# A change to a kernel

A Trainium2 kernel in raw Bass. Each change is traced through the code before it is run; then its result is given, and at the end why.

## The inputs

From the reference program:

~~~python
D_MODEL = 2048
BATCH = 1
SEQ = 256
DEPTH = 2
DEC_BATCH = 1
DEC_SEQ = 64
PAST_LEN = 512
CHUNK = 64
QBLOCK = 128
HEAD_DIM = 64
MIX_WIDTH = D_MODEL
GROUP_WIDTH = MIX_WIDTH // 4
A_HEADS = GROUP_WIDTH // HEAD_DIM
A_KV_HEADS = 2
A_WINDOW = 128
A_WIN_CHUNKS = A_WINDOW // CHUNK
B_HEADS = 4
B_QK_DIM = 64
B_V_DIM = GROUP_WIDTH // B_HEADS
C_HEADS = 8
C_Q_RANK = 384
C_KV_RANK = 128
C_NOPE = 64
C_ROPE = 32
C_V_DIM = GROUP_WIDTH // C_HEADS
ROPE_THETA = 10000.0
D_HEADS = 8
D_HEAD_DIM = GROUP_WIDTH // D_HEADS
D_FF = 4 * D_MODEL
PLE_DIM = 256
NORM_EPS = 1e-6
NEG = -1e30
IN_SPLITS = (A_HEADS * HEAD_DIM, A_KV_HEADS * HEAD_DIM, A_KV_HEADS * HEAD_DIM,
             B_HEADS * 2 * B_QK_DIM, B_HEADS * 2 * B_QK_DIM, B_HEADS * B_V_DIM,
             C_Q_RANK, C_KV_RANK, C_ROPE,
             D_HEADS * D_HEAD_DIM, D_HEADS * D_HEAD_DIM, D_HEADS * D_HEAD_DIM, D_HEADS)
IN_WIDTH = sum(IN_SPLITS)
kernel_name = 'hybrid_stream_encoder_step'
~~~

The reference program's inputs, by name, type and shape:

~~~text
x_prompt: float32 [1, 256, 2048]
x_sample: float32 [1, 64, 2048]
p_prompt: float32 [2, 1, 256, 256]
p_sample: float32 [2, 1, 64, 256]
cache_a_k: float32 [2, 1, 128, 2, 64]
cache_a_v: float32 [2, 1, 128, 2, 64]
cache_b_k: float32 [2, 1, 512, 4, 2, 64]
cache_b_v: float32 [2, 1, 512, 4, 128]
cache_c_kv: float32 [2, 1, 512, 128]
cache_c_krope: float32 [2, 1, 512, 32]
cache_d_k: float32 [2, 1, 512, 8, 64]
cache_d_v: float32 [2, 1, 512, 8, 64]
cache_d_logf: float32 [2, 1, 512, 8]
g_mix: float32 [2, 2048]
w_in: float32 [2, 2048, 4392]
a_gq: float32 [2, 64]
a_gk: float32 [2, 64]
a_sinks: float32 [2, 8]
b_gq: float32 [2, 64]
b_gk: float32 [2, 64]
b_lq1: float32 [2, 64]
b_lk1: float32 [2, 64]
b_lq2: float32 [2, 64]
b_lk2: float32 [2, 64]
b_gout: float32 [2, 128]
c_gcq: float32 [2, 384]
c_wq_up: float32 [2, 384, 768]
c_gckv: float32 [2, 128]
c_wkv_up: float32 [2, 128, 1024]
c_gqn: float32 [2, 64]
c_gkn: float32 [2, 64]
c_gqr: float32 [2, 32]
c_gkr: float32 [2, 32]
d_gq: float32 [2, 64]
d_gk: float32 [2, 64]
d_bf: float32 [2, 8]
w_out: float32 [2, 2048, 2048]
g_mlp: float32 [2, 2048]
w_up: float32 [2, 2048, 8192]
w_down: float32 [2, 8192, 2048]
g_ple: float32 [2, 2048]
w_ple: float32 [2, 256, 2048]
w_ple_gate: float32 [2, 2048, 2048]
~~~

## The kernel

This version passes the check below. Parts that the changes do not touch are left out, as marked.

~~~python
import concourse.bass as bass
from concourse import mybir
from contextlib import ExitStack
DM, SEQ, DSEQ, PAST, DEPTH = 2048, 256, 64, 512, 2
TOK = SEQ + DSEQ
CHUNK, WINDOW = 64, 128
HD = 64
ROPE, CQR, CKVR = 32, 384, 128
FF, PLE = 8192, 256
EPS = 1e-6
NEG = -1e30
KB = DM // 128
UK = 2
RING = 4
# ... lines 15 to 24 left out
VOFF, _n = {}, 0
for _name, _w in VECS:
# ... lines 27 to 29 left out
GROUPS = "AABBCCDD"
MAPS = 4
# ... lines 32 to 36 left out
def build(nc, I, O):
# ... lines 38 to 41 left out
    with ctx:
        f32r = mybir.dt.float32r
        top = [nc.sbuf_base + (-nc.sbuf_base) % 64]
        def sb(name, shape, dtype=f32, at=None):
            words = 1
            for n in shape[1:]:
                words *= n
            if at is None:
                at = top[0]
                top[0] += 4 * (words + (-words) % 8)
            return nc.alloc_sbuf_tensor_at(name, shape, dtype, offset=at)
        def sem(name):
            return ctx.enter_context(nc.semaphore(name))
        x = sb("x", [128, KB, TOK])
        at = top[0]
        xg = sb("xg", [128, KB * TOK + 64])
        xhi = sb("xhi", [128, KB, TOK], f32r, at)
        at = top[0]
        hid = sb("hid", [128, KB, TOK])
        hhi = sb("hhi", [128, KB, TOK], f32r, at)
        ring = sb("ring", [128, RING, 1024])
# ... lines 63 to 67 left out
        arena = sb("arena", [128, KB * TOK])
        proj_bd = arena[:, 0:3 * 1536].rearrange("p (t n) -> p t n", t=3)
        plout = arena[:, :].rearrange("p (b n) -> p b n", b=KB)
# ... lines 71 to 88 left out
        at = top[0]
        proj_ac = sb("proj_ac", [128, 3, 768], at=at)
# ... lines 91 to 105 left out
        end, top[0] = top[0], region
        cqT_pad = cqT[:, 3 * TOK:]
        whi = sb("whi", [128, RING, 1024], f32r)
# ... lines 109 to 115 stand in the diff
        ps = ctx.enter_context(nc.psum_tensor("ps", [128, 8, 512], f32))
        psf = ps[:, :, :].rearrange("p b n -> p (b n)")
        ident = table[:, T_ID:T_ID + 128]
# ... lines 119 to 124 left out
            w = dict(VECS)[name]
            return vec[:, VOFF[name]:VOFF[name] + w]
        raw_loaded = [sem(f"raw_loaded{i}") for i in range(RING)]
# ... lines 128 to 133 stand in the diff
        hi_ready = sem("hi_ready")
        lo_ready = sem("lo_ready")
        acc_ready = sem("acc_ready")
# ... lines 137 to 142 left out
        proj_copied = sem("proj_copied")
# ... lines 144 to 186 left out
        pad_cleared = sem("pad_cleared")
        cleared = sem("cleared")
        pe_passed = sem("pe_passed")
# ... lines 190 to 197 stand in the diff
        SLOPE_A = [2.0 ** -(h + 1) for h in range(8)]
        SLOPE_B = [2.0 ** -(2 * (h + 1)) for h in range(4)]
        WIN = {"A": [(0, 8, 2, 512, 0), (1, 4, 4, 256, 512)],
               "B": [(2, 8, 2, 512, 0), (3, 8, 2, 512, 512), (4, 8, 2, 512, 1024)],
               "C": [(5, 8, 2, 512, 0), (6, 2, 16, 40, 512)],
               "D": [(7, 8, 2, 512, 0), (8, 8, 2, 512, 512), (9, 8, 2, 512, 1024)]}
        CHUNK_AT = {c[0]: c for cs in WIN.values() for c in cs}
# ... lines 205 to 223 stand in the diff
                    AT[_j, _place], _todo = _todo[:_n], _todo[_n:]
# ... lines 225 to 232 stand in the diff
        N_NORM = len(NORM)
        PREP = {}
        for j, g in enumerate(GROUPS):
# ... lines 236 to 247 left out
        KEXTENT = {"A": HD, "B": HD, "C": CEXT, "D": DEXT}
# ... lines 249 to 263 left out
        def kdT(j):
            return kT[0:KEXTENT[GROUPS[j]], :, :]
# ... lines 266 to 273 left out
        def query_src(j, m, t):
            g, hh = GROUPS[j], j % 2
# ... lines 276 to 278 left out
        def new_key_src(j, m, t):
            g, hh = GROUPS[j], j % 2
            if g == "A":
                return proj(g)[:, t, 512 + hh * HD:512 + (hh + 1) * HD]
            if g == "B":
                return proj(g)[:, t, 512 + hh * 256 + m * HD:512 + hh * 256 + (m + 1) * HD]
            return kext_of(g)[:, (5, 6, 4)[t], m, :]
        def cached_key_src(j, m, t):
            g = GROUPS[j]
            return kcache[:, t, m * HD:(m + 1) * HD] if g in "AB" else kext_of(g)[:, t, m, :]
        def values(j, col, w, t):
            g, hh = GROUPS[j], j % 2
# ... lines 291 to 299 left out
        def _(sp):
            def load(l, q4, u, dst_cols, src, tail=False):
                s = u % RING
                if tail:
                    sp.wait_ge(lo_ready, l * TAIL + 4 * q4 + u + 1 - TAIL0 - RING)
                else:
                    sp.wait_ge(unit_used, l * UNITS + 4 * q4 + u + 1)
                dst = ring[:, s, 0:dst_cols]
# ... lines 308 to 318 stand in the diff
            sp.dma_start(arena[0:DSEQ, 0:DM], I["x_sample"][0, :, :]).then_inc(x_loaded, 16)
            with sp.Fori(0, DEPTH) as l:
                for i, (no, u) in enumerate(STREAM):
                    if no == "lat":
                        hh, part = u // 3, u % 3
                        c0 = hh * 384 + part * 192
                        src = (I["c_wq_up"][l, :, c0:c0 + 192].rearrange("(a p) n -> p a n", p=128) if part < 2
# ... lines 326 to 331 stand in the diff
                    if ncol == 40:
# ... lines 333 to 351 stand in the diff
                             hid[:, :, :].rearrange("p a b -> p (a b)")[:, tile * DM:(tile + 1) * DM]).then_inc(x_loaded, 16)
            sp.wait_ge(y_copied, 12)
            sp.dma_start(O["y_sample"][0, :, :], arena[0:DSEQ, 0:DM]).then_inc(x_loaded, 16)
            sp.wait_ge(x_loaded, 96)
# ... lines 356 to 358 left out
        def _(pool):
            def hold(s, value):
                pool.wait_ge(s, value)
                pool.sem_inc(pool_passed, 1)
            pool.dma_start(table[:, :], I["table"]).then_inc(table_loaded, 16)
            pool.sem_inc(proj_free, 1)
            for t, val in ((ones[:, :], 1.0), (eps[:, :], EPS), (xg[:, KB * TOK:], 0.0),
# ... lines 366 to 368 left out
            with pool.Fori(0, DEPTH) as l:
                hold(job_out, l * 8 + 1)
                with nc.allow_non_contiguous_dma("feature-major gains"):
                    pool.dma_start(gains[:, 0, :], I["g_mix"][l, :].rearrange("(a p) -> p a", p=128)).then_inc(mix_loaded, 16)
                hold(half_free, l * CHUNKS + 2)
                nc.gpsimd.memset(cqT_pad, 0.0).then_inc(pad_cleared, 1)
                for name, w in VECS:
                    src = I[name][l, :] if name != "lam_init" else I["lam_init"][l, :]
                    pool.dma_start(vec[:, VOFF[name]:VOFF[name] + w], src.partition_broadcast(128)).then_inc(vec_loaded, 16)
                with nc.allow_non_contiguous_dma("feature-major gains"):
                    for i, name in enumerate(("g_mlp", "g_ple")):
                        pool.dma_start(gains[:, 1 + i, :], I[name][l, :].rearrange("(a p) -> p a", p=128)).then_inc(vec_loaded, 16)
                pool.dma_start(flog[:, 0:4, :], I["cache_d_logf"][l, 0, :, :].rearrange("(t p) h -> p t h", p=128))\
                    .then_inc(fc_loaded, 16)
                def loads(j):
                    g, hh = GROUPS[j], j % 2
                    if j:
                        hold(prep_full, l * N_PREP + prep_no(j - 1, len(PREP[j - 1])))
                    if g == "A":
                        pool.dma_start(kcache[:, 3, 0:HD], I["cache_a_k"][l, 0, :, hh, :]).then_inc(kc_loaded, 16)
                    elif g in "BD":
                        src = (I["cache_b_k"][l, 0].rearrange("(t p) h c d -> p t (h c d)", p=128) if g == "B"
                               else I["cache_d_k"][l, 0].rearrange("(t p) h d -> p t (h d)", p=128))
                        pool.dma_start(kcache[:, :, :], src[:, :, hh * 256:(hh + 1) * 256]).then_inc(kc_loaded, 16)
                    elif hh == 0:
                        pool.dma_start(kcache[:, :, 0:CKVR], I["cache_c_kv"][l, 0].rearrange("(t p) d -> p t d", p=128))\
                            .then_inc(kc_loaded, 16)
                        pool.dma_start(kcache[:, :, CKVR:CKVR + ROPE],
                                       I["cache_c_krope"][l, 0].rearrange("(t p) d -> p t d", p=128)).then_inc(kc_loaded, 16)
                    hold(job_out, l * 8 + j + 1)
                    if g == "A":
                        pool.dma_start(vtok[:, 3, 0:HD], I["cache_a_v"][l, 0, :, hh, :]).then_inc(vc_loaded, 16)
# ... lines 401 to 445 left out
                pool.dma_start(otmp[:, 0:2, :], I["p_prompt"][l, 0].rearrange("(t p) n -> p t n", p=128)).then_inc(ple_loaded, 16)
                pool.dma_start(otmp[0:DSEQ, 2, :], I["p_sample"][l, 0]).then_inc(ple_loaded, 16)
                with pool.Fori(0, TAIL // RING) as u4:
                    for s in range(RING):
                        hold(hi_ready, l * TAIL + RING * u4 + s + 1)
                        nc.gpsimd.tensor_tensor(wlo[:, s, :], ring[:, s, :], whi[:, s, :].bitcast(f32), ALU.subtract)\
# ... lines 452 to 457 left out
        def _(pe):
            mm = nc.tensor.matmul
            def hold(s, value):
                pe.wait_ge(s, value)
                pe.sem_inc(pe_passed, 1)
            def unit(l, n):
                hold(raw_loaded[n % RING], 16 * (l * SLOT + n // RING + 1))
                return ring[:, n % RING, :]
            def tail_unit(l, q4, u):
                hold(lo_ready, l * TAIL + 4 * q4 + u + 1 - TAIL0)
                return [w[:, u % RING, :].rearrange("p (a n) -> p a n", a=UK) for w in (whi, wlo)]
            def product(out, w, k, m, x2, start, stop):
                (hi, lo), (xh, xl), cols = w, x2, slice(m * 128, (m + 1) * 128)
# ... lines 471 to 481 stand in the diff
                        if m == 3 and u == 0 and before_last:
                            before_last()
                        for k in range(nk):
                            last = product(ps[:, 4 * half + m, 0:TOK], w, k, m, src(u * nk + k),
                                           u == 0 and k == 0, u == units - 1 and k == nk - 1)
                        if u == units - 1 and m < 3:
                            last.then_inc(bank_full, 1)
                    last.then_inc(unit_used, 1)
            def x_block(k):
                return xhi[:, k, :], xlo[:, k, :]
            def hid_block(k):
                return hhi[:, k, :], hlo[:, k, :]
            def rms_feature(l, p, half):
                hold(acc_ready, l * 3 + p + 1)
# ... lines 496 to 502 stand in the diff
                    if no == 0:
                        hold(gained, l * KB + min(KB, (u + 1) * nk + 1))
                w, out = ring[:, POS[no, u] % RING, :], ps[:, chunk_bank(no) + t, :]
                if ncol == 40:
                    n = (ROPE, 8)[u]
                    wv, out, blocks, o = w[:, 0:KB * n].rearrange("p (a n) -> p a n", a=KB), out[:, ROPE * u:ROPE * u + n], KB, 0
                else:
                    wv, out, blocks, o = w[:, 0:nk * ncol].rearrange("p (a n) -> p a n", a=nk), out[:, 0:ncol], KB, u * nk
                for k in range(nk):
                    at = (o + k) * TOK + t * 128
                    last = mm(out, xg[:, at:at + 128], wv[:, k, :], start=(o + k == 0), stop=(o + k == blocks - 1))
                if t == 2:
# ... lines 515 to 523 stand in the diff
                g = GROUPS[j] if j != "lat" else None
                for i, (what, m) in enumerate(PREP[j]):
                    b = i % 4
# ... lines 527 to 544 left out
            def latents(l, j):
# ... lines 546 to 552 left out
                w = [unit(l, POS["lat", 3 * hh + i])[:, 0:576].rearrange("p (a n) -> p a n", a=3) for i in range(2)]
                for t in range(3):
                    for i in range(2):
                        for k in range(3):
                            last = mm(ps[:, t, i * 192:(i + 1) * 192], cqT[:, k * TOK + t * 128:k * TOK + t * 128 + 128],
# ... lines 558 to 560 left out
                    else:
                        last.then_inc(unit_used, 2)
                wk = unit(l, POS["lat", 3 * hh + 2])[:, 0:512]
# ... lines 564 to 574 left out
                last.then_inc(unit_used, 1)
            def score_map(l, q):
# ... lines 577 to 579 left out
                k0, ns = PAST - cached_keys(g), samples(g)
# ... lines 581 to 583 left out
                n0 = min(ns, 512)
# ... lines 585 to 660 left out
            for k in range(KB):
# ... lines 662 to 664 left out
                tr(ps[:, k % 8, 128:256], hflat[:, DM + k * 128:DM + (k + 1) * 128])
                tr(ps[:, k % 8, 256:TOK], arena[0:DSEQ, k * 128:(k + 1) * 128]).then_inc(x_full, 1)
            pe.sem_inc(unit_used, RING)
            with pe.Fori(0, DEPTH) as l:
                hold(half_free, l * CHUNKS + 2)
                for no, u, t in pieces("A"):
                    w_in_piece(l, no, u, t)
                    if (no, u, t) == (0, 7, 2):
                        hold(acc_ready, l * 3 + 1)
                        for tile in range(3):
                            last = mm(ps[:, 3, tile:tile + 1], acc[:, tile * 128:(tile + 1) * 128], ones[:, 0:1],
                                      start=True, stop=True)
                        last.then_inc(rms_summed, 1)
                for j, g in enumerate(GROUPS):
                    if j:
                        hold(hid_copied, l * 16 + 2 * j)
                    if j == 4:
# ... lines 682 to 684 left out
                        prep(l, "lat")
# ... lines 686 to 688 left out
                    if j == 6:
                        hold(flog_ready, l + 1)
                        hold(fc_loaded, 16 * (l + 1))
                        for tiles in ([0, 1, 2, 3, 4], [5, 6]):
                            for n, t in enumerate(tiles):
                                rows = DSEQ if t == 4 else 128
                                for e in tiles[:n]:
                                    mm(ps[:, 0, t * 8:(t + 1) * 8], ones[:, :], flog[:, e, :], start=(e == tiles[0]), stop=False)
                                last = mm(ps[:, 0, t * 8:(t + 1) * 8], tri[0:rows, :], flog[0:rows, t, :], start=(n == 0), stop=True)
                        last.then_inc(fcum_full, 1)
                    fill(l, j, "prep")
                    if g in "AB":
                        hold(kc_loaded, 16 * (l * KC[-1] + KC[j]))
                        hold(group_ready, l * 4 + "ABCD".index(g) + 1)
                    else:
                        hold(ext_ready, l * 4 + j - 3)
# ... lines 705 to 718 stand in the diff
                            rms_feature(l, 1, 1)
                    for c in range(4):
                        gemm_chunk(l, 35 + 16 * g + 2 * c, c % 2, 8 + 8 * g + c, hid_block,
                                   before_unit=(lambda u: hold(hid_ready, l * 64 + g * 16 + 2 * u + 2)) if c == 0 else None)
# ... lines 723 to 729 left out
                for c in range(4):
                    hold(half_free, l * CHUNKS + 36 + c + 1)
                    w = tail_unit(l, 91, c)
                    for m in range(4):
                        for k in range(2):
                            last = product(ps[:, 4 * (c % 2) + m, 0:TOK], w, k, m, (pleh[:, k, :], plel[:, k, :]),
                                           k == 0, k == 1)
# ... lines 737 to 743 stand in the diff
                        rms_feature(l, 2, 1)
            hold(half_free, DEPTH * CHUNKS + 2)
            for i in range(12):
# ... lines 747 to 753 left out
        def norm_views(name):
# ... lines 755 to 757 left out
            if name == "C":
                return [(proj_ac[:, :, a:a + w].rearrange("p t (h d) -> p t h d", d=w), 3, 1, w, 3 * i)
                        for i, (a, w) in enumerate(((0, CQR), (CQR, CKVR), (512, ROPE)))]
# ... lines 761 to 764 left out
        def sq_views(name):
            out, at = [], 0
            for _, t, h, w, _ in norm_views(name):
                out.append(sq[:, at:at + t * h * w].rearrange("p (t h d) -> p t h d", t=t, h=h))
                at += t * h * w
            return out
        def prep_target(j, what, m, b):
# ... lines 772 to 777 left out
            K = KEXTENT[GROUPS[j]]
# ... lines 779 to 782 left out
            k0 = PAST - cached_keys(GROUPS[j])
            return kT[0:K, m, k0:PAST], ps[0:K, b, k0:PAST]
# ... lines 785 to 787 left out
        def _(act):
            A = nc.scalar.activation
# ... lines 790 to 793 left out
            def upper_halves(l, n):
                for s in range(RING):
                    act.wait_ge(raw_loaded[s], 16 * (l * SLOT + n + 1))
                    act.wait_ge(unit_used, l * UNITS + RING * n + s + 1)
                    A(whi[:, s, :], ring[:, s, :], ACT.Copy).then_inc(hi_ready, 1)
# ... lines 799 to 802 left out
            def rms_root(l, n, src, dst):
                act.wait_ge(rms_summed, l * N_RMS + n + 1)
                A(dst, src, ACT.Sqrt, bias=eps[:, 0:1], scale=1.0 / DM).then_inc(rms_ready, 1)
# ... lines 806 to 818 left out
            def prep(l, j):
# ... lines 820 to 839 left out
            def attention(l, j):
# ... lines 841 to 857 left out
                for fb in range(2):
                    act.wait_ge(oT_full, l * 16 + 2 * j + fb + 1)
                    A(hid[:, 2 * j + fb, :], ps[:, 4 - fb, 0:TOK], ACT.Copy).then_inc(hid_copied, 1)
            act.wait_ge(cleared, 1)
            with act.Fori(0, DEPTH) as l:
# ... lines 863 to 865 left out
                act.wait_ge(proj_copied, l * N_WIN + 2)
                norm(l, "A")
                for j, g in enumerate(GROUPS):
                    if j == 2:
                        act.wait_ge(lam_in, l + 1)
                        A(lam[:, 2:4], lam[:, 0:2], ACT.Exp).then_inc(lam_exp, 1)
                        act.wait_ge(proj_copied, l * N_WIN + 5)
                        norm(l, "B")
                    if j == 4:
                        act.wait_ge(proj_copied, l * N_WIN + 7)
# ... lines 876 to 880 left out
                        prep(l, "lat")
                    if g == "C":
                        hh = j - 4
                        for i in range(0, 7, 2):
                            if i < 6:
                                act.wait_ge(lat_full, l * 16 + 8 * hh + 2 + i + 1)
                            else:
                                act.wait_ge(unit_used, l * UNITS + POS["lat", 3 * hh + 2] + 1 + RING)
# ... lines 889 to 895 left out
                    if j == 6:
                        act.wait_ge(proj_copied, l * N_WIN + 10)
# ... lines 898 to 905 stand in the diff
                    rms_root(l, 1 + g, ps[:, 7, 0:TOK], rroot[:, :])
                    with act.Fori(3, 16) as i:
                        upper_halves(l, 27 + 16 * g + i)
                for i in range(9):
                    upper_halves(l, 91 + i)
# ... lines 911 to 917 left out
        def _(dve):
# ... lines 919 to 921 left out
            def done(ins):
                count[0] += 1
                ins.then_inc(step, 1)
                dve.wait_ge(step, here[0] + count[0])
# ... lines 926 to 928 left out
            def add(out, a, b):
                return V.tensor_tensor(out, a, b, ALU.add)
            def squares_pass(l, chunks):
                dve.wait_ge(half_free, l * CHUNKS + 2 + chunks)
                done(mul(hid[:, :, :], x[:, :, :], x[:, :, :]))
                V.tensor_reduce(acc[:, 0:TOK], hid[:, :, :].rearrange("p b t -> p t b"), X, ALU.add).then_inc(acc_ready, 1)
            def gain_split(l, p, chunks):
                dve.wait_ge(half_free, l * CHUNKS + 2 + chunks)
                for b in range(0, KB, 2):
                    for i in range(2):
                        last = V.tensor_scalar(xhi[:, b + i, :], x[:, b + i, :], gains[:, p, b + i:b + i + 1], None, ALU.mult)
                    done(last)
                    for i in range(2):
                        V.scalar_tensor_tensor(out=xlo[:, b + i, :], in0=x[:, b + i, :], scalar=gains[:, p, b + i:b + i + 1],
                                               in1=xhi[:, b + i, :].bitcast(f32), op0=ALU.mult, op1=ALU.subtract)\
                            .then_inc(split_ready, 1)
            def copy_chunk(l, no):
                _, units, nk, ncol, c0 = CHUNK_AT[no]
                g = [g for g in "ABCD" if CHUNK_AT[no] in WIN[g]][0]
                if no == WIN[g][0][0]:
                    dve.wait_ge(proj_free, l * 4 + {"A": 1, "B": 1, "C": 2, "D": 3}[g])
                for t in range(3):
                    if t < 2:
                        dve.wait_ge(proj_full, l * 2 * N_WIN + 2 * no + t + 1)
                    else:
                        dve.wait_ge(unit_used, l * UNITS + POS[no, units - 1] + 1 + RING)
                    if no == 0 and t == 0:
                        dve.wait_ge(rms_ready, l * N_RMS + 1)
                        done(V.reciprocal(rtok[:, :], rroot[:, 0:3]))
                    last = V.tensor_scalar(proj(g)[:, t, c0:c0 + ncol], ps[:, chunk_bank(no) + t, 0:ncol],
                                           rtok[:, t:t + 1], None, ALU.mult)
                last.then_inc(proj_copied, 1)
            def filled(l, j, place):
# ... lines 962 to 967 stand in the diff
                for (_, t, h, w, o), s in zip(norm_views(name), sq_views(name)):
                    last = V.tensor_reduce(ssq[:, o:o + t * h], s, X, ALU.add)
# ... lines 970 to 972 left out
                done(V.reciprocal(rstd[:, 0:tot], root[:, 0:tot]))
# ... lines 974 to 976 left out
                done(last)
# ... lines 978 to 981 left out
            def rope(x1, x2, c, s, a, b):
                mul(a, x2, s)
                done(mul(b, x1, s))
                mul(x1, x1, c)
                done(mul(x2, x2, c))
                V.tensor_tensor(x1, x1, a, ALU.subtract)
                return add(x2, x2, b)
            def prep(l, j):
# ... lines 990 to 994 left out
            def bias_and_max(l, j, maps):
                g, hh = GROUPS[j], j % 2
                for m in maps:
# ... lines 998 to 1000 left out
                    if g in "AB":
                        slope = (SLOPE_A[hh * 4 + m] if g == "A" else SLOPE_B[hh * 2 + m // 2]) / scale_of(g)
                        nd = T_NDA if g == "A" else T_NDB
                        for n, lo, hi, c in ((DSEQ, 0, ns, T_NDS + 576 - ns), (128, 576, 704, nd + 128), (128, 704, 960, nd)):
                            last = V.scalar_tensor_tensor(out=S[0:n, lo:hi], in0=table[0:n, c:c + hi - lo], scalar=slope,
                                                          in1=S[0:n, lo:hi], op0=ALU.mult, op1=ALU.add)
                        done(last)
# ... lines 1008 to 1016 left out
                    if g == "A":
                        sink = v("a_sinks")[:, q:q + 1].broadcast_to([128, 3])
                        done(V.tensor_tensor(mx[:, q, :], mx[:, q, :], sink, ALU.max))
                        V.tensor_tensor(es[:, q, :], sink, mx[:, q, :], ALU.subtract).then_inc(sink_ready, 1)
                    V.tensor_scalar(sm[:, q, :], mx[:, q, :], -scale_of(g), None, ALU.mult).then_inc(shift_ready, 1)
            def attention(l, j):
# ... lines 1023 to 1026 left out
                for i, it in enumerate(its):
# ... lines 1028 to 1032 left out
                    if g == "A":
                        done(add(sums[:, q, :], sums[:, q, :], es[:, q, :]))
                    done(V.reciprocal(rinv[:, q:q + len(maps), :], sums[:, q:q + len(maps), :]))
                    if g == "B":
                        done(V.tensor_scalar(rinv[:, q + 1, :], rinv[:, q + 1, :], lam[:, 5:6], None, ALU.mult))
                        P0, P1 = prob[:, q % 4, :], prob[:, q % 4 + 1, :]
                        spans = ((0, 576, DSEQ), (576, 704, 128), (704, 960, 128))
                        for t, (lo, hi, n) in enumerate(spans):
                            last = V.tensor_scalar(P1[0:n, lo:hi], P1[0:n, lo:hi], rinv[0:n, q + 1, t:t + 1], None, ALU.mult)
                        done(last)
                        for t, (lo, hi, n) in enumerate(spans):
                            last = V.scalar_tensor_tensor(out=P0[0:n, lo:hi], in0=P0[0:n, lo:hi], scalar=rinv[0:n, q, t:t + 1],
                                                          in1=P1[0:n, lo:hi], op0=ALU.mult, op1=ALU.subtract)
# ... lines 1046 to 1056 left out
                    if g == "B":
# ... lines 1058 to 1060 left out
                    if g == "B" or it != its[-1]:
                        last.then_inc(out_copied, 1)
                    else:
                        done(last)
                        V.tensor_copy(otmp[:, 0, 0:1], otok[:, 0, 0:1]).then_inc(out_copied, 1)
                    filled(l, j, f"V{i}")
                if g == "B":
# ... lines 1068 to 1071 left out
                filled(l, j, "out")
            def block_done(l, n0, no, m, units=8):
                if m < 3:
# ... lines 1075 to 1083 stand in the diff
                last.then_inc(half_free, 1)
            V.memset(ps[:, :, :], 0.0).then_inc(x_copied, 1)
            dve.sem_inc(job_out, 1)
            dve.wait_ge(cleared, 1)
            for k in range(KB):
                dve.wait_ge(x_full, k + 1)
                last = V.tensor_copy(x[:, k, :], ps[:, k % 8, 0:TOK])
                if k < KB - 1:
# ... lines 1092 to 1094 left out
            with dve.Fori(0, DEPTH) as l:
# ... lines 1096 to 1104 left out
                done(mul(otmp[:, 0, HD:2 * HD], v("b_lq2"), v("b_lk2")))
                V.tensor_reduce(lam[:, 0:2], otmp[:, 0, 0:2 * HD].rearrange("p (a d) -> p a d", a=2), X, ALU.add)\
# ... lines 1107 to 1110 left out
                for j, g in enumerate(GROUPS):
                    if j == 2:
                        dve.wait_ge(lam_exp, l + 1)
                        done(V.tensor_tensor(lam[:, 4:5], lam[:, 2:3], lam[:, 3:4], ALU.subtract))
                        done(add(lam[:, 5:6], lam[:, 4:5], vec[:, VOFF["lam_init"]:VOFF["lam_init"] + 1]))
                        norm(l, "B")
                        gain(heads("B", 0, 512), v("b_gq"), 3, 8, HD)
                        gain(heads("B", 512, 1024), v("b_gk"), 3, 8, HD).then_inc(group_ready, 1)
                    if j == 4:
# ... lines 1120 to 1122 left out
                        done(mul(proj_ac[:, :, 512:544], proj_ac[:, :, 512:544],
# ... lines 1124 to 1134 left out
                        V.tensor_scalar(d, u, 1.0, 1e-30, ALU.subtract, ALU.add).then_inc(fz_ready, 1)
# ... lines 1136 to 1148 left out
                    if g == "C":
                        hh = j - 4
                        for t in range(3):
                            if t < 2:
                                dve.wait_ge(lat_full, l * 16 + 8 * hh + t + 1)
                            else:
                                dve.wait_ge(unit_used, l * UNITS + POS["lat", 3 * hh + 1] + 1 + RING)
# ... lines 1156 to 1180 left out
                    if j == 6:
                        norm(l, "D")
                        gain(heads("D", 0, 512), v("d_gq"), 3, 8, HD)
                        gain(heads("D", 512, 1024), v("d_gk"), 3, 8, HD).then_inc(group_ready, 1)
                        dve.wait_ge(group_ready, 4 * l + 4)
                        dve.wait_ge(fcum_full, l + 1)
                        done(V.tensor_copy(fcum[:, :, :], ps[:, 0, 0:56].rearrange("p (t h) -> p t h", t=7)))
                    if g == "D":
                        hh = j % 2
                        K, Q = kext_of("D"), qext_of("D")
# ... lines 1191 to 1193 left out
                        sel = slice(hh * 4, hh * 4 + 4)
                        V.tensor_copy(K[:, 0:4, :, 0:HD], kcache[:, :, :].rearrange("p t (m d) -> p t m d", m=MAPS))
                        nk = proj_bd[:, :, 512 + hh * 256:768 + hh * 256].rearrange("p t (m d) -> p t m d", m=MAPS)
                        nq = proj_bd[:, :, hh * 256:(hh + 1) * 256].rearrange("p t (m d) -> p t m d", m=MAPS)
                        V.tensor_copy(K[:, 4:5, :, 0:HD], nk[:, 2:3, :, :])
                        V.tensor_copy(K[:, 5:7, :, 0:HD], nk[:, 0:2, :, :])
# ... lines 1200 to 1205 left out
                            .then_inc(ext_ready, 1)
                    prep(l, j)
                    filled(l, j, "prep")
# ... lines 1209 to 1221 stand in the diff
                with dve.Fori(0, FG) as g:
                    here[0] = l * STEPS + g * UP_STEPS
                    at0 = count[0]
                    dve.wait_ge(rms_ready, l * N_RMS + g + 2)
                    V.reciprocal(rfeat[:, :], rroot[:, :]).then_inc(inv_ready, 1)
# ... lines 1227 to 1233 stand in the diff
                                done(ins)
                            else:
                                ins.then_inc(half_free, 1)
                                dve.wait_ge(half_free, l * CHUNKS + 2 + 4 + 8 * g + c + 1)
                            mul(hhi[:, 4 * c + m, :], t0[:, m % 2, :], t0[:, m % 2, :])
                            done(mul(t1[:, m % 2, :], t0[:, m % 2, :], t0[:, m % 2, :]))
                            V.tensor_tensor(hlo[:, 4 * c + m, :], t1[:, m % 2, :], hhi[:, 4 * c + m, :].bitcast(f32),
# ... lines 1241 to 1247 stand in the diff
                done(V.tensor_copy(pleh[:, :, :], ps[:, 4:6, 0:TOK]))
                V.tensor_tensor(plel[:, :, :], ps[:, 4:6, 0:TOK], pleh[:, :, :].bitcast(f32), ALU.subtract)\
                    .then_inc(pleT_copied, 1)
# ... lines 1251 to 1257 stand in the diff
                dve.wait_ge(rms_ready, l * N_RMS + N_RMS)
                V.reciprocal(rfeat[:, :], rroot[:, :]).then_inc(inv_ready, 1)
                dve.wait_ge(inv_ready, (l + 1) * (FG + 1))
                def finish(b):
                    dve.wait_ge(sig_ready, l * 16 + b + 1)
                    done(mul(plout[:, b, :], t1[:, b % 2, :], plout[:, b, :]))
                    last = add(x[:, b, :], x[:, b, :], plout[:, b, :])
                    if b % 4 == 3:
                        last.then_inc(half_free, 1)
                for b in range(KB):
# ... lines 1268 to 1274 stand in the diff
                finish(KB - 1)
                V.memset(lam[:, 7:8], 0.0).then_inc(step, STEPS - count[0])
                dve.wait_ge(half_free, (l + 1) * CHUNKS + 2)
            hflat = hid[:, :, :].rearrange("p a b -> p (a b)")
            for i in range(12):
# ... lines 1280 to 1282 left out
                dst = hflat[:, t * DM + q * 512:t * DM + (q + 1) * 512] if t < 2 else arena[0:DSEQ, q * 512:(q + 1) * 512]
                V.tensor_copy(dst, ps[0:n, i % 8, :]).then_inc(y_copied, 1)
OUTS = [("y_prompt", (1, SEQ, DM)), ("y_sample", (1, DSEQ, DM)),
# ... lines 1286 to 1293 left out
def constants():
# ... lines 1295 to 1308 left out
    half = ROPE // 2
    inv = np.float32(10000.0) ** (-np.arange(half, dtype=np.float32) / np.float32(half))
    for tile, first in enumerate((0, 128, PAST)):
        ang = ((first + p).astype(np.float32)[:, None] * inv).astype(np.float32)
# ... lines 1313 to 1316 left out
def kernel(**inputs):
# ... lines 1318 to 1321 left out
    arrays, I, O = {}, {}, {}
    for name, a in {**inputs, **constants()}.items():
        a = np.ascontiguousarray(a)
        arrays[f"in_{name}"] = a
        I[name] = nc.dram_tensor(f"in_{name}", a.shape, mybir.dt.from_np(a.dtype), kind="ExternalInput").ap()
    for name, shape in OUTS:
        O[name] = nc.dram_tensor(f"out_{name}", shape, mybir.dt.float32, kind="ExternalOutput").ap()
# ... lines 1329 to 1331 left out
~~~

## The check

Each version is built for the chip and then run in the instruction-level simulator with its race detector on. The run must end, and the outputs must be finite and agree with the reference within bounds. A version can fail by a data race, a semaphore race, a deadlock, NaN or inf, wrong values, a read of memory that it has not written, or a refusal by the build. The simulator fills memory that was never written with NaN and refuses most reads of bytes that still belong to an earlier tile.

## Change 1, to the kernel above

~~~diff
--- before.py
+++ after.py
@@ -109,7 +109,7 @@
         wlo = sb("wlo", [128, RING, 1024], f32r)
         at = top[0]
         xlo = sb("xlo", [128, KB, TOK], f32r)
-        htmp = sb("htmp", [128, 2, 4, TOK], f32r, at)
+        htmp = sb("htmp", [128, 4, TOK], f32r, at)
         hlo = sb("hlo", [128, KB, TOK], f32r)
         assert max(end, top[0]) <= nc.sbuf_usable_end
         sq = prob[:, :, :].rearrange("p a b -> p (a b)")
@@ -128,6 +128,8 @@
         unit_used = sem("unit_used")
         bank_full = sem("bank_full")
         half_free = sem("half_free")
+        wout_full = sem("wout_full")
+        wout_added = sem("wout_added")
         hid_ready = sem("hid_ready")
         gained = sem("gained")
         split_ready = sem("split_ready")
@@ -190,8 +192,9 @@
         pool_passed = sem("pool_passed")
         step = sem("dve_step")
         block = ctx.enter_context(nc.Block())
-        UNITS, TAIL0 = 400, 76
+        UNITS, TAIL0 = 400, 100
         TAIL = UNITS - TAIL0
+        MLP0 = TAIL0 + 8
         SLOT = UNITS // RING
         CHUNKS = 44
         N_RMS = 2 + FG
@@ -205,19 +208,22 @@
         N_WIN = len(CHUNK_AT)
         FILL = {0: {"prep": 6, "copied": 1, "T0": 7, "V0": 1, "T1": 9, "V1": 1, "T2": 7, "V2": 1, "T3": 6, "V3": 1},
                 1: {"prep": 3, "copied": 1, "T0": 4, "V0": 1, "T1": 6, "V1": 1, "T2": 6, "V2": 1, "T3": 6, "V3": 1, "out": 2},
-                2: {"prep": 8, "copied": 1, "T0": 3, "V0": 1, "T1": 3, "V1": 1, "out": 1},
-                3: {"prep": 1, "copied": 1, "T0": 4, "V0": 1, "T1": 2, "V1": 1, "out": 2},
+                2: {"prep": 8, "copied": 1, "T0": 8, "V0": 1, "T1": 6, "V1": 2, "out": 4},
                 4: {"norm": 6, "lat": 9, "copied": 1, "T0": 4, "V0": 1, "T1": 3, "V1": 1, "T2": 4, "V2": 1, "T3": 4,
                     "V3": 1, "out": 1},
                 5: {"lat": 9, "copied": 1, "T0": 2, "V0": 1, "T1": 6, "V1": 1, "T2": 6, "V2": 1, "T3": 6,
                     "V3": 1, "out": 2}}
+        OUT_K = [(0, 4), (4, 12)]
+        OUT_FILL = {3: {"prep": 3, "copied": 1, "T0": 3, "V0": 1, "T1": 3, "V1": 2, "out": 3},
+                    6: {"prep": 3, "T0": 1, "V0": 1, "T1": 1, "T2": 1, "V2": 1, "T3": 1},
+                    7: {"prep": 1, "T0": 1, "V0": 1, "T1": 1, "T2": 1, "V2": 1, "T3": 1}}
         def pieces(g):
             return [(no, u, t) for no, units, _, _, _ in WIN[g] for u in range(units) for t in range(3)]
         AT = {}
         STREAM = [(no, u) for no, u, t in pieces("A") if t == 0]
         for _g, _next in ("AB", "BC", "CD"):
             _todo = pieces(_next)
-            for _j in [j for j, g in enumerate(GROUPS) if g == _g]:
+            for _j in [j for j, g in enumerate(GROUPS) if g == _g and j in FILL]:
                 for _place, _n in FILL[_j].items():
                     if _place == "lat":
                         STREAM += [("lat", 3 * (_j - 4) + i) for i in range(3)]
@@ -225,8 +231,21 @@
                     STREAM += [(no, u) for no, u, t in AT[_j, _place] if t == 0]
                     assert all(x[0] == y[0] for x, y in zip(AT[_j, _place], AT[_j, _place][1:]))
             assert not _todo
+            if _g == "B":
+                STREAM += [("out0", i) for i in range(KB // 2)]
+        STREAM += [("out1", i) for i in range(KB)]
+        OUT_AT = {}
+        for _round, _jobs in enumerate(((3,), (6, 7))):
+            _n = 0
+            for _j in _jobs:
+                for _place, _w in OUT_FILL[_j].items():
+                    OUT_AT[_j, _place] = [(_round, _n + i) for i in range(_w)]
+                    _n += _w
+            assert _n == KB
         assert len(STREAM) == TAIL0
         POS = {unit: i for i, unit in enumerate(STREAM)}
+        def out_bank(b):
+            return 5 + b % 3
         def chunk_bank(no):
             return 0 if no == 1 else 5
         NORM = {n: i for i, n in enumerate(["A", "B", "O2", "O3", "C", "L4", "L5", "D"])}
@@ -308,11 +327,10 @@
                 if len(src.shape) == 3:
                     dst = dst.rearrange("p (a n) -> p a n", a=src.shape[1])
                 sp.dma_start(dst, src).then_inc(raw_loaded[s], 16)
-            def chunk(l, q4, w, rows, cols, ncol, kb, tail=False):
+            def chunk(l, q4, w, rows, cols, ncol, kb):
                 for u in range(KB // kb):
                     src = w[l, bass.ds(rows + u * kb * 128, kb * 128), bass.ds(cols, ncol)]
-                    load(l, q4, u, kb * ncol, src.rearrange("(a p) n -> p a n", p=128),
-                         tail and u >= RING if tail == "first" else tail)
+                    load(l, q4, u, kb * ncol, src.rearrange("(a p) n -> p a n", p=128), True)
             for tile in range(2):
                 sp.dma_start(hid[:, :, :].rearrange("p a b -> p (a b)")[:, tile * DM:(tile + 1) * DM],
                              I["x_prompt"][0, tile * 128:(tile + 1) * 128, :]).then_inc(x_loaded, 16)
@@ -326,6 +344,11 @@
                                else I["c_wkv_up"][l, :, hh * 512:(hh + 1) * 512])
                         load(l, i // RING, i % RING, (576, 576, 512)[part], src)
                         continue
+                    if no in ("out0", "out1"):
+                        (k0, k1), n = OUT_K[int(no[3])], (256, 128)[int(no[3])]
+                        load(l, i // RING, i % RING, (k1 - k0) * n,
+                             I["w_out"][l, k0 * 128:k1 * 128, u * n:(u + 1) * n].rearrange("(a p) n -> p a n", p=128))
+                        continue
                     _, _, nk, ncol, c0 = CHUNK_AT[no]
                     first = {"A": W_A, "B": W_B, "C": W_CL, "D": W_D}[[g for g in WIN if CHUNK_AT[no] in WIN[g]][0]]
                     cols, rows = (first + c0, ncol), (u * nk * 128, nk * 128)
@@ -333,19 +356,22 @@
                         cols, rows = ((W_CR, ROPE), (W_F, 8))[u], (0, DM)
                     src = I["w_in"][l, rows[0]:rows[0] + rows[1], cols[0]:cols[0] + cols[1]]
                     load(l, i // RING, i % RING, nk * cols[1], src.rearrange("(a p) n -> p a n", p=128))
-                chunk(l, 19, I["w_out"], 0, 0, 512, 2, "first")
-                with sp.Fori(1, 4) as c:
-                    chunk(l, 19 + 2 * c, I["w_out"], 0, 512 * c, 512, 2, True)
+                for c in range(4):
+                    for u in range(2):
+                        n, k = 2 * c + u, OUT_K[1][1] + 2 * u
+                        load(l, (TAIL0 + n) // RING, n % RING, 1024,
+                             I["w_out"][l, k * 128:(k + 2) * 128, 512 * c:512 * (c + 1)].rearrange("(a p) n -> p a n", p=128),
+                             n >= RING)
                 with sp.Fori(0, FG) as g:
                     with sp.Fori(0, 4) as c:
-                        chunk(l, 27 + 16 * g + 2 * c, I["w_up"], 0, DM * g + 512 * c, 512, 2, True)
+                        chunk(l, 27 + 16 * g + 2 * c, I["w_up"], 0, DM * g + 512 * c, 512, 2)
                     with sp.Fori(0, 4) as c:
-                        chunk(l, 35 + 16 * g + 2 * c, I["w_down"], DM * g, 512 * c, 512, 2, True)
+                        chunk(l, 35 + 16 * g + 2 * c, I["w_down"], DM * g, 512 * c, 512, 2)
                 for c in range(4):
                     load(l, 91, c, 1024, I["w_ple"][l, :, 512 * c:512 * (c + 1)].rearrange("(a p) n -> p a n", p=128),
                          True)
                 with sp.Fori(0, 4) as c:
-                    chunk(l, 92 + 2 * c, I["w_ple_gate"], 0, 512 * c, 512, 2, True)
+                    chunk(l, 92 + 2 * c, I["w_ple_gate"], 0, 512 * c, 512, 2)
             for tile in range(2):
                 sp.wait_ge(y_copied, 4 * (tile + 1))
                 sp.dma_start(O["y_prompt"][0, tile * 128:(tile + 1) * 128, :],
@@ -471,11 +497,11 @@
                 mm(out, lo[:, k, cols], xh, start=start, stop=False)
                 mm(out, hi[:, k, cols], xl, start=False, stop=False)
                 return mm(out, hi[:, k, cols], xh, start=False, stop=stop)
-            def gemm_chunk(l, q4, half, chunk_no, src, before_unit=None, before_last=None):
-                units, nk = KB // UK, UK
+            def gemm_chunk(l, q4, half, chunk_no, src, before_unit=None, before_last=None, units=KB // UK, first=0):
+                nk = UK
                 hold(half_free, l * CHUNKS + chunk_no + 1)
                 for u in range(units):
-                    w = tail_unit(l, q4, u)
+                    w = tail_unit(l, q4, first + u)
                     if before_unit:
                         before_unit(u)
                     for m in range(4):
@@ -496,7 +522,9 @@
                 mm(ps[:, 4 * half + 3, 0:TOK], ones[:, :], acc[:, 0:TOK], start=True, stop=True).then_inc(rms_summed, 1)
             def w_in_piece(l, no, u, t):
                 _, units, nk, ncol, _ = CHUNK_AT[no]
-                if (u, t) == (0, 0) and no > 1:
+                if (u, t) == (0, 0) and no == WIN["D"][0][0]:
+                    hold(wout_added, l * 2 * KB + KB)
+                elif (u, t) == (0, 0) and no > 1:
                     hold(proj_copied, l * N_WIN + (1 if no == 2 else no))
                 if t == 0:
                     unit(l, POS[no, u])
@@ -515,9 +543,26 @@
                     last.then_inc(unit_used, 1)
                 elif u == units - 1:
                     last.then_inc(proj_full, 1)
+            def w_out_block(l, r, b):
+                if b < 3:
+                    hold(proj_copied, l * N_WIN + (7, 10)[r])
+                else:
+                    hold(wout_added, l * 2 * KB + r * KB + b - 2)
+                k0, k1 = OUT_K[r]
+                per_unit = (2, 1)[r]
+                at = POS[f"out{r}", b // per_unit]
+                if b % per_unit == 0:
+                    unit(l, at)
+                w = ring[:, at % RING, :].rearrange("p (a n) -> p a n", a=k1 - k0)
+                c = b % per_unit * 128
+                for k in range(k0, k1):
+                    last = mm(ps[:, out_bank(b), 0:TOK], w[:, k - k0, c:c + 128], hid[:, k, :], start=(k == k0), stop=(k == k1 - 1))
+                last.then_inc(unit_used if b % per_unit == per_unit - 1 else wout_full, 1)
             def fill(l, j, place):
                 for no, u, t in AT.get((j, place), []):
                     w_in_piece(l, no, u, t)
+                for r, b in OUT_AT.get((j, place), []):
+                    w_out_block(l, r, b)
             def tr(out, in_):
                 return nc.tensor.transpose(out, in_, ident[0:in_.shape[0], 0:in_.shape[0]])
             def prep(l, j):
@@ -705,14 +750,14 @@
                     prep(l, j)
                     attention(l, j)
                 hold(hid_copied, (l + 1) * 16)
-                with pe.Fori(0, 2) as c2:
-                    for h in range(2):
-                        gemm_chunk(l, 19 + 4 * c2 + 2 * h, h, c2 * 2 + h, hid_block,
-                                   before_unit=lambda u: hold(split_ready, l * 48 + 2 * u + 2))
+                hold(wout_added, (l + 1) * 2 * KB)
+                for c in range(4):
+                    gemm_chunk(l, TAIL0 // RING, c % 2, c, lambda k: hid_block(OUT_K[1][1] + k), units=2, first=2 * c,
+                               before_unit=(lambda u: hold(split_ready, l * 36 + 4)) if c == 0 else None)
                 with pe.Fori(0, FG) as g:
                     for c in range(4):
                         gemm_chunk(l, 27 + 16 * g + 2 * c, c % 2, 4 + 8 * g + c, x_block,
-                                   before_unit=(lambda u: hold(split_ready, l * 48 + 16 + 2 * u + 2)) if c == 0 else None,
+                                   before_unit=(lambda u: hold(split_ready, l * 36 + 4 + 2 * u + 2)) if c == 0 else None,
                                    before_last=(lambda: hold(rms_ready, l * N_RMS + g + 2)) if c == 1 else None)
                         if c == 0:
                             hold(half_free, l * CHUNKS + 8 * g + 6)
@@ -737,7 +782,7 @@
                         last.then_inc(bank_full if m < 3 else unit_used, 1)
                 for c in range(4):
                     gemm_chunk(l, 92 + 2 * c, c % 2, 40 + c, x_block,
-                               before_unit=(lambda u: hold(split_ready, l * 48 + 32 + 2 * u + 2)) if c == 0 else None,
+                               before_unit=(lambda u: hold(split_ready, l * 36 + 20 + 2 * u + 2)) if c == 0 else None,
                                before_last=(lambda: hold(rms_ready, l * N_RMS + N_RMS)) if c == 1 else None)
                     if c == 0:
                         hold(half_free, l * CHUNKS + 42)
@@ -898,8 +943,8 @@
                         norm(l, "D")
                     prep(l, j)
                     attention(l, j)
-                with act.Fori(0, 8) as i:
-                    upper_halves(l, 19 + i)
+                for i in range(2):
+                    upper_halves(l, TAIL0 // RING + i)
                 with act.Fori(0, FG) as g:
                     with act.Fori(0, 3) as i:
                         upper_halves(l, 27 + 16 * g + i)
@@ -962,6 +1007,12 @@
                 for no, u, t in AT.get((j, place), []):
                     if t == 2 and u == CHUNK_AT[no][1] - 1:
                         copy_chunk(l, no)
+                for r, b in OUT_AT.get((j, place), []):
+                    if r == 0 and b % 2 == 0:
+                        dve.wait_ge(wout_full, l * KB // 2 + b // 2 + 1)
+                    else:
+                        dve.wait_ge(unit_used, l * UNITS + POS[f"out{r}", b // (2, 1)[r]] + 1 + RING)
+                    add(x[:, b, :], ps[:, out_bank(b), 0:TOK], x[:, b, :]).then_inc(wout_added, 1)
             def norm(l, name):
                 n = l * N_NORM + NORM[name] + 1
                 dve.wait_ge(sq_ready, n)
@@ -1075,9 +1126,9 @@
                     dve.wait_ge(bank_full, l * 3 * CHUNKS + 3 * no + m + 1)
                 else:
                     dve.wait_ge(unit_used, l * UNITS + n0 + units + RING)
-            def add_chunk(l, n0, no, half, blk):
+            def add_chunk(l, n0, no, half, blk, units=8):
                 for m in range(4):
-                    block_done(l, n0, no, m)
+                    block_done(l, n0, no, m, units)
                     d = x[:, blk + m, :] if isinstance(blk, int) else x[:, bass.ds(blk + m, 1), :]
                     s = ps[:, 4 * half + m, 0:TOK] if isinstance(blk, int) else ps[:, 4 * half + m:4 * half + m + 1, 0:TOK]
                     last = add(d, s, d)
@@ -1209,13 +1260,12 @@
                     attention(l, j)
                 assert count[0] < STEPS - 40
                 dve.wait_ge(hid_copied, (l + 1) * 16)
-                for b in range(0, KB, 4):
-                    done(V.tensor_copy(htmp[:, b // 4 % 2, :, :], hid[:, b:b + 4, :]))
-                    done(V.tensor_tensor(hlo[:, b:b + 4, :], hid[:, b:b + 4, :], htmp[:, b // 4 % 2, :, :].bitcast(f32), ALU.subtract))
-                    V.tensor_copy(hhi[:, b:b + 4, :], htmp[:, b // 4 % 2, :, :].bitcast(f32)).then_inc(split_ready, 4)
-                with dve.Fori(0, 2) as c2:
-                    for h in range(2):
-                        add_chunk(l, TAIL0 + 16 * c2 + 8 * h, c2 * 2 + h, h, c2 * 8 + h * 4)
+                own = slice(OUT_K[1][1], KB)
+                done(V.tensor_copy(htmp[:, :, :], hid[:, own, :]))
+                done(V.tensor_tensor(hlo[:, own, :], hid[:, own, :], htmp[:, :, :].bitcast(f32), ALU.subtract))
+                V.tensor_copy(hhi[:, own, :], htmp[:, :, :].bitcast(f32)).then_inc(split_ready, 4)
+                for c in range(4):
+                    add_chunk(l, TAIL0 + 2 * c, c, c % 2, 4 * c, units=2)
                 gain_split(l, 1, 4)
                 squares_pass(l, 4)
                 UP_STEPS = 2 * KB - 4
@@ -1227,7 +1277,7 @@
                     dve.wait_ge(inv_ready, l * (FG + 1) + g + 1)
                     for c in range(4):
                         for m in range(4):
-                            block_done(l, TAIL0 + 32 + 64 * g + 8 * c, 4 + 8 * g + c, m)
+                            block_done(l, MLP0 + 64 * g + 8 * c, 4 + 8 * g + c, m)
                             ins = V.scalar_tensor_tensor(out=t0[:, m % 2, :], in0=ps[:, 4 * (c % 2) + m, 0:TOK], scalar=0.0,
                                                          in1=rfeat[:, :], op0=ALU.max, op1=ALU.mult)
                             if m < 3:
@@ -1241,7 +1291,7 @@
                                             ALU.subtract).then_inc(hid_ready, 1)
                     assert count[0] - at0 == UP_STEPS
                     for c in range(4):
-                        add_chunk(l, TAIL0 + 64 + 64 * g + 8 * c, 8 + 8 * g + c, c % 2, 4 * c)
+                        add_chunk(l, MLP0 + 32 + 64 * g + 8 * c, 8 + 8 * g + c, c % 2, 4 * c)
                 here[0] = l * STEPS
                 count[0] += (FG - 1) * UP_STEPS
                 dve.wait_ge(pleT_full, l + 1)
@@ -1251,7 +1301,7 @@
                 gain_split(l, 2, 4 + 8 * FG)
                 for c in range(4):
                     for m in range(4):
-                        block_done(l, TAIL0 + 288 + c, 36 + c, m, 1)
+                        block_done(l, MLP0 + 256 + c, 36 + c, m, 1)
                         last = V.tensor_copy(plout[:, 4 * c + m, :], ps[:, 4 * (c % 2) + m, 0:TOK])
                     last.then_inc(half_free, 1)
                 squares_pass(l, 4 + 8 * FG)
@@ -1268,7 +1318,7 @@
                     c, m = b // 4, b % 4
                     if b and m == 0:
                         finish(b - 1)
-                    block_done(l, TAIL0 + 292 + 8 * c, 40 + c, m)
+                    block_done(l, MLP0 + 260 + 8 * c, 40 + c, m)
                     mul(t0[:, b % 2, :], ps[:, 4 * (c % 2) + m, 0:TOK], rfeat[:, :]).then_inc(sig_in, 1)
                     if m:
                         finish(b - 1)
~~~

### Trace

1. Inventory, in diff order.
- `htmp` loses its double buffer.
- Semaphores `wout_full` and `wout_added` are new.
- `TAIL0` goes from 76 to 100, and `MLP0` is new.
- `FILL` is repacked, with job 3 removed. `OUT_K`, `OUT_FILL`, `OUT_AT`, units `out0`/`out1` and `out_bank` (PSUM banks 5 to 7) are new.
- SP gets the new loads, and `chunk` loses its `tail` argument.
- `gemm_chunk` gets `units` and `first`.
- The hold of chunk 7 in `w_in_piece` changes.
- `w_out_block` and the calls in `fill` and `filled` are new.
- The tail w_out covers K blocks 12 to 15 only, so `split_ready` goes from 48 to 36 per layer.
- ACT runs two `upper_halves` for w_out, and the DVE's later unit bases are written from `MLP0`.

2. Stream lengths. A has 8+4, B 24, C 8+2, D 24, lat 6: 76. Adding 8 `out0` and 16 `out1` gives 100 = `TAIL0`. The tail has 8 for w_out, 4·64 for the MLP, 4 for ple and 32 for the gate: 300 = 400−100. `MLP0` = 108 = 4·27, 108+256 = 364 = 4·91, and 368 = 4·92. All bases agree.

3. Fill sums. B needs 72: job 0 gives 40 and job 1 gives 32. C needs 30: job 2 gives 8+1+8+1+6+2+4 = 30. D needs 72: 36+36. Chunk 5 has 24 pieces and ends exactly at T1 (8+1+8+1+6), so the one-chunk-per-place assert holds. OUT round 0: 3+1+3+1+3+2+3 = 16. Round 1: 9+7 = 16.

4. Does the stream order equal the PE's order? `out0` is appended after job 2's pieces and consumed in job 3, before the lat and D units of job 4. `out1` comes after all D units and is consumed in jobs 6 and 7. A two-block unit may straddle places, but nothing else is consumed in job 3 between its halves. The order matches.

5. Loads. `out0` is 4 K blocks by 256 columns and `out1` is 8 by 128: 1024 words each, one ring slot. The generic wait `unit_used >= l*UNITS + i + 1` with the initial `RING` fits, since each unit increments once: `out0` at its odd block, `out1` at each block. For the tail, n = 0..7 uses q4 = (100+n)//4 and slot n%4. The first four wait on `unit_used`; n = 4 waits for `lo_ready >= l*300 + 1`, which is the Pool's read of slot 0. Nothing overwrites an unread slot.

6. Are the hid blocks there when read? Round 0 reads k = 0..3 in job 3, after `hold(hid_copied, l*16+2*j)` with 6. Round 1 reads 4..11 in job 6 after 12. ACT writes `2*j+fb`, so both are covered. After ACT's copies the DVE overwrites only blocks 12..15 before the tail. `squares_pass` overwrites the whole of `hid` after the DVE has itself waited for every out unit and the tail chunks.

7. Banks 5 to 7. Block 0 of round 0 holds `proj_copied` 7, so all C copies are out. Block b ≥ 3 holds `wout_added` b−2, the add of b−3, which used the same bank. Chunk 7 now holds `wout_added` l*32+16, so all round 0 adds are done; that also implies the dropped `proj_copied` 7. Round 1 holds `proj_copied` 10. The tail holds `(l+1)*32` before reusing the banks. Every reuse in these hunks has its wait.

8. Can those holds deadlock? The DVE adds a place's blocks after that place, so a place with more than three blocks would wait on itself. The largest is 3. Job 3: prep 0–2, copied 3, T0 4–6 (block 6 needs block 3), V0 7, T1 8–10 (10 needs 7), V1 11–12, out 13–15 (15 needs 12). Rounds in jobs 6 and 7 have mostly one block each; block 8 needs 5 and block 15 needs 12. No cycle follows from these counts. Whether the DVE calls `filled(l, j, "copied")` and each T place is in omitted lines; the visible calls are prep, V{i} and out, and chunk ends in T places require T calls.

9. Counts on the DVE's wait. In round 0 an even block waits `wout_full >= l*8 + b//2 + 1`, written `l * KB // 2`, where `l` is a loop register value. Does `//` work on it? The product comes first, so the value is 0 or 8, exact. The other printed waits only multiply `l`; support for the operator is not shown. Odd blocks wait for `unit_used` POS+1+RING, with their own unit. Increments per layer are 8 on `wout_full` and 32 on `wout_added`, all from one engine each.

10. `add(x[:, b, :], ps..., x...)` has one PSUM input, legal for VectorE. Two adds to one x block are separated by many completion waits (`done`) in the attention. Do earlier readers of x conflict? The producer of `xg` is ordered through `gained`, the PE's chunk 0 and the DVE's waits. The residual moves no earlier than job 3, so the current layer's norm is unaffected.

11. Tail arithmetic. `hid_block(12 + k)` with k = 0..3 meets weight rows `(12+2u)*128`, columns 512c, and x blocks 4c+m. `tail_unit(l, 25, 2c+u)` waits `lo_ready` 2c+u+1 and takes slot (2c+u)%4. `block_done` for m = 3 waits TAIL0+2c+2+RING. Together the three K ranges 0–4, 4–12 and 12–16 cover w_out once.

12. Split and `htmp`. `split_ready` gets 4+16+16 = 36, and the holds use +4, +4+2u+2 and +20+2u+2. `htmp` aliases `xlo`, but `gain_split` waits for `half_free`, after the PE held the `hhi` copy. The hi copy over `hid` follows two `done`s. ACT's n = 25, 26 then 27.. gives 75 rounds, as `TAIL // RING`.

13. The C copy moves from job 3 to job 2 T1 and waits `proj_free` 2. If the Pool raised it only after job 2 the PE would hang. Those lines are omitted, but D's copy already sits at the same place of job 4, with value 3.

14. Weighing: no printed line fails. The riskiest new access is the reuse of banks 5 to 7 between out blocks, closed by `hold(wout_added, l * 2 * KB + r * KB + b - 2)`. The remaining doubt is the omitted `filled` calls and the floor division on `l`. The forecast is a pass.

Verdict before the run: it passes the check (chance of passing: 77 in 100).

### Result

The version passed the check.

## Why change 1 passed

A near version deadlocked:

~~~text
DeadlockException: Deadlock detected!
simulate(): machine quiescent with 7 timeline(s) still parked — deadlock:
  Core 0: PE waits for DVE, DVE waits for PE.
  The program has branches, so an instruction said to be still to come may never run.
  Core 0: PE is stuck at I-5625 (EventSemaphore, just before kernel.py:496): half_free (Sem106) is 6 and must be >= 7. DVE I-11331 (TensorTensor, kernel.py:974) adds 1 on each pass of its loop, and DVE is stuck in that loop at I-11523; 19 more instructions would add to it.
[cut]
~~~

From that version to this one:

~~~diff
--- before.py
+++ after.py
@@ -195,4 +195,5 @@
         UNITS, TAIL0 = 400, 100
         TAIL = UNITS - TAIL0
+        MLP0 = TAIL0 + 8
         SLOT = UNITS // RING
         CHUNKS = 44
@@ -1277,5 +1278,5 @@
                     for c in range(4):
                         for m in range(4):
-                            block_done(l, TAIL0 + 32 + 64 * g + 8 * c, 4 + 8 * g + c, m)
+                            block_done(l, MLP0 + 64 * g + 8 * c, 4 + 8 * g + c, m)
                             ins = V.scalar_tensor_tensor(out=t0[:, m % 2, :], in0=ps[:, 4 * (c % 2) + m, 0:TOK], scalar=0.0,
                                                          in1=rfeat[:, :], op0=ALU.max, op1=ALU.mult)
@@ -1291,5 +1292,5 @@
                     assert count[0] - at0 == UP_STEPS
                     for c in range(4):
-                        add_chunk(l, TAIL0 + 64 + 64 * g + 8 * c, 8 + 8 * g + c, c % 2, 4 * c)
+                        add_chunk(l, MLP0 + 32 + 64 * g + 8 * c, 8 + 8 * g + c, c % 2, 4 * c)
                 here[0] = l * STEPS
                 count[0] += (FG - 1) * UP_STEPS
@@ -1301,5 +1302,5 @@
                 for c in range(4):
                     for m in range(4):
-                        block_done(l, TAIL0 + 288 + c, 36 + c, m, 1)
+                        block_done(l, MLP0 + 256 + c, 36 + c, m, 1)
                         last = V.tensor_copy(plout[:, 4 * c + m, :], ps[:, 4 * (c % 2) + m, 0:TOK])
                     last.then_inc(half_free, 1)
@@ -1318,5 +1319,5 @@
                     if b and m == 0:
                         finish(b - 1)
-                    block_done(l, TAIL0 + 292 + 8 * c, 40 + c, m)
+                    block_done(l, MLP0 + 260 + 8 * c, 40 + c, m)
                     mul(t0[:, b % 2, :], ps[:, 4 * (c % 2) + m, 0:TOK], rfeat[:, :]).then_inc(sig_in, 1)
                     if m:
~~~

The easiest break is the DVE's count of weight units after w_out. The PE adds to `unit_used` once per unit, and the tail w_out has shrunk to 8 units, so the MLP starts at unit 108, not at `TAIL0 + 32` = 132. `MLP0 = TAIL0 + 8` keeps the wait right. For the first up chunk `block_done(l, MLP0 + 64 * g + 8 * c, ...)` asks, at m = 3, for `unit_used` 108 + 8 + 4 = 120, which the PE reaches at that chunk's end.

The near version kept `TAIL0 + 32 + 64 * g + 8 * c`: 132 + 8 + 4 = 144. In layer 0 the PE may run two up chunks before it needs a half back. `half_free` is 2 + 4 = 6 after the w_out chunks, so chunks 4 and 5 start (5 and 6 required) and chunk 6 needs 7. By then `unit_used` is 4 + 108 + 16 = 128, short of 144. The message agrees: PE at `half_free` 6, needing 7, with the DVE waiting for the PE. The part shown does not name the DVE's semaphore. By the printed counts it is `unit_used`, at m = 3 of the first up chunk: that is the first wait whose value differs between the two versions, and 128 cannot reach 144.

The deciding rule comes from the code: a cumulative wait must match the increments that its producer can reach before it blocks. The chip was not run.

The trace in hindsight. The forecast was right. Step 2 decided it: `MLP0` = 108 = 4·27 ties the DVE's base to the PE's `q4` of 27. The last step instead named banks 5 to 7 as the riskiest place.

Step 8 is too wide in "a place with more than three blocks would wait on itself": it holds for the prep, T and V places, where the DVE reaches `filled` only after PE work behind the place, but not for copied and out. `filled` waits and adds block by block, so with four blocks in a copied or out place the DVE can add block 0 as soon as `wout_full` or `unit_used` reports it, and block 3 then gets its bank.

The other steps' counts hold. Steps 8, 9 and 13 left doubts that the printed lines do not settle: the `filled` calls, support for `//` on `l`, and where `proj_free` is raised. The run settles that none of them fails here.

To carry over. When a change shortens a stretch of a cumulatively counted unit stream, recompute every later wait base on the consumer and compare it with the producer's count at the point where the producer next blocks.
